# A change to a kernel

A Trainium2 kernel in raw Bass. Each change is traced through the code before it is run; then its result is given, and at the end why.

## The inputs

From the reference program:

~~~python
D_MODEL = 1024
BATCH = 1
SEQ = 512
DEPTH = 2
HEAD_DIM = 64
ROPE_DIM = HEAD_DIM // 4
ROPE_THETA = 500000.0
Q_BLOCK = 128
LN_EPS = 1e-5
DIFF_HEADS = 4
NSA_HEADS = 8
NSA_KV_HEADS = 2
NSA_CMP_LEN = 32
NSA_CMP_STRIDE = 16
NSA_CMP_HIDDEN = 256
NSA_SEL_LEN = 64
NSA_TOPK = 8
NSA_WINDOW = 512
NSA_Q_BLOCK = 64
NSA_N_BRANCH = 3
NSA_BIG = 1e4
NEG = -1e30
FOX_HEADS = D_MODEL // HEAD_DIM
FOX_WIDTH = FOX_HEADS * HEAD_DIM
D_FF = 4 * D_MODEL
ALPHA = (2 * DEPTH) ** 0.25
BETA = (8 * DEPTH) ** -0.25
N_EVEN = (DEPTH + 1) // 2
N_ODD = DEPTH // 2
DIFF_QK = DIFF_HEADS * 2 * HEAD_DIM
DIFF_V = DIFF_HEADS * 2 * HEAD_DIM
NSA_Q = NSA_HEADS * HEAD_DIM
NSA_KV = NSA_KV_HEADS * HEAD_DIM
EVEN_SPLITS = (DIFF_QK, DIFF_QK, DIFF_V, NSA_Q, NSA_KV, NSA_KV, NSA_KV, NSA_KV, NSA_KV, NSA_KV, NSA_HEADS * NSA_N_BRANCH)
EVEN_COLS = sum(EVEN_SPLITS)
EVEN_MIX = DIFF_V + NSA_Q
ODD_SPLITS = (FOX_WIDTH, FOX_WIDTH, FOX_WIDTH, FOX_HEADS)
ODD_COLS = sum(ODD_SPLITS)
DEPTH_2 = 1
def setup_inputs(seed=0):
    out = dict(first_inputs(seed))
    for name, value in second_inputs(seed + 1).items():
        if name != "x":
            out[name + "_2"] = value
    return out
def setup_inputs(seed=0):
    import zlib
    import numpy as np
    out = dict(_drawn_inputs(seed))
    spreads = {}
    factors = {'diff_subln': 23.651,
     'nsa_pe': 30.325,
     'nsa_cmp_b1': 56.516,
     'ctx_2': 8.0,
     'c_ctx_2': 8.0,
     'b_ada_2': 4.245,
     'ssd_conv_b_2': 8.0,
     'ssd_dt_bias_2': 3.251,
     'ssd_d_2': 35.161,
     'ssd_norm_w_2': 4.602,
     'pool_scale_2': 8.0,
     'ln1_b_2': 2.776,
     'ffn_conv_b_2': 8.0,
     'ln2_b_2': 2.852,
     'nsa_cmp_w1': 2.95}
    for name, (base, spread) in spreads.items():
        noise = np.random.default_rng([zlib.crc32(name.encode()), seed]).standard_normal(out[name].shape)
        drawn = base * np.exp(spread * noise) if base else spread * noise
        out[name] = __import__('jax').numpy.asarray(drawn.astype(out[name].dtype))
    for name, factor in factors.items():
        out[name] = (out[name] * factor).astype(out[name].dtype)
    return out
~~~

## The kernel

This version passes the check below. Parts that the changes do not touch are left out, as marked.

~~~python
import math
from contextlib import ExitStack
import numpy as np
import concourse.bass as bass
from concourse import mybir
F32 = mybir.dt.float32
F32R = mybir.dt.float32r
ALU = mybir.AluOpType
ACT = mybir.ActivationFunctionType
AX = mybir.AxisListType
P = 128
D = 1024
S = 512
TT = S // P
KT = D // P
# ... lines 16 to 33 left out
def shape_constants():
# ... lines 35 to 48 left out
    cc, cs = rope(np.concatenate([cmp_end, cmp_end]))
# ... lines 50 to 75 left out
    scale = 1.0 / math.sqrt(S * HD)
# ... lines 77 to 93 left out
        self.total, self.base, self.before, self.own = {}, {}, {}, {}
    def add(self, stage, **counts):
        self.before[stage] = dict(self.total)
# ... lines 97 to 104 left out
def build(nc, A, out, debug=None):
    where = A["where"]
    st = Stages()
# ... lines 108 to 126 left out
    SLAB = {"cmp": (0, 2), "dft": (3, 1)}
# ... lines 128 to 169 left out
    with ctx:
        def sb(name, shape):
            return ctx.enter_context(nc.sbuf_tensor(name + "_sb", shape, F32))
        def pb(name):
            return ctx.enter_context(nc.psum_tensor(name, [P, 512], F32))
        def sem(name):
            return ctx.enter_context(nc.semaphore(name))
        X = sb("X", [P, TT, D])
        with ExitStack() as overlay:
            Hh, Hl, Wh, Wl, XTh, XTl, _, KSr, tabr = (overlay.enter_context(nc.sbuf_tensor(name, shape, F32R)) for name, shape in (
# ... lines 180 to 182 left out
        wide = sb("wide", [P, 32, S])
# ... lines 184 to 186 left out
        kb = sb("kb", [P, 2, S])
        XT = sb("XT", [P, KT, S])
        ring = sb("ring", [P, 2, 4096])
        KS4 = sb("KS4", [P, 4, S])
# ... lines 191 to 212 left out
        ones = sb("ones", [P, P])
# ... lines 214 to 216 left out
        bd = sb("bd", [P, 2, 256])
        poolw = sb("poolw", [P, 2, P])
        tks = sb("tks", [P, 160])
        ncs = sb("ncs", [P, TT, 16])
        ecs = sb("ecs", [P, TT, 16])
# ... lines 222 to 232 left out
        G = [pb(f"G{i}") for i in range(4)]
        TR = [pb(f"TR{i}") for i in range(2)]
# ... lines 235 to 248 left out
        quarters = sem("slab_quarters_used")
# ... lines 250 to 316 left out
        s_two = sem("vector_steps_second")
        s_twoa = sem("scalar_steps_second")
        s_twop = sem("tensor_steps_second")
        s_twog = sem("gpsimd_steps_second")
        s_twod = sem("second_inputs_in")
# ... lines 322 to 329 left out
        def slab(s):
            return ring[:, s % 2, :].rearrange("p (k c) -> p k c", k=KT)
# ... lines 332 to 341 left out
        def high_split(act, stage, n, i=0, first=False):
# ... lines 343 to 347 left out
            nc.scalar.activation(Wh[:, n % 4, c], raw_quarter(Q)[:, c], ACT.Copy).then_inc(w_hi, 1)
        def low_split(eng, tt_, stage, n, i=0):
# ... lines 350 to 352 left out
            tt_(out=Wl[:, n % 4, c], in0=raw_quarter(Q)[:, c], in1=Wh[:, n % 4, c], op=ALU.subtract).then_inc(w_lo, 1)
# ... lines 354 to 366 left out
        def col(name, n=0, rows_=P):
            return cols2[0:rows_, C2[name] + n:C2[name] + n + 1]
        def tiles(a, b):
            return wide[:, a:b, :].rearrange("p a b -> p (a b)")
        xbcT, Z, Btok = wide[:, 0:8, :], wide[:, 11:15, :], wide[:, 15, :]
        CX = tiles(8, 11).rearrange("p (a b) -> p a b", b=CTX)
        STATE = wide[:, 8:10, :]
        CT = KS4[:, :, :].rearrange("p a (b n) -> p (a b) n", n=CTX)
        CTh, CTl = (Hl[:, a:a + 4, :].rearrange("p a (b n) -> p (a b) n", n=CTX) for a in (0, 4))
        fnetT, CXT = wide[:, 16:18, :], wide[:, 18:20, :]
        ctok = KS4[:, :, :].rearrange("p (t a) n -> p t (a n)", t=2)
# ... lines 378 to 384 stand in the diff
            return KS4[:, 2 * (t % 2) + h, :] if stage == "x4" else wide[:, 2 * t + h, :]
        X_HIGH = {"x4": 32, "x5": 40}
        FEATURES2 = [4, 5, 6, 7, 0, 1, 2, 3]
        gbc = KS4[:, :, :].rearrange("p a b -> p (a b)")
        SCF = SC[:, :, :, :].rearrange("p a b c -> p (a b c)")
        PAD_L = 528
        PTF = PT[:, :, :].rearrange("p a b -> p (a b)")
        PB, D1, D2 = (x[:, n:n + 2 * PAD_L].rearrange("p (a b) -> p a b", a=2) for x, n in ((SCF, 1024), (SCF, 1024 + 2 * PAD_L), (PTF, 0)))
        D8 = PTF[:, 2 * PAD_L:3 * PAD_L]
        R = kb
# ... lines 395 to 491 left out
        def stage_high(act, n):
# ... lines 493 to 496 left out
            for x, src in ((0, QT), (2, KTT)):
                nc.scalar.activation(staged(n)[:, x, :], src[:, n, :], ACT.Copy).then_inc(staged_hi, 1)
        def fox_scalar(act):
# ... lines 500 to 507 left out
            def scale(n):
                act.wait_ge(pair_rec, 4 * n + 4)
                for e in range(2):
                    p = pair_scores(n, e, 3)
                    nc.scalar.activation(p, p, ACT.Copy, scale=rsp[:, n % 2, 3, e:e + 1]).then_inc(pair_scaled_act, 1)
            def mixed_high(n):
# ... lines 514 to 516 left out
                nc.scalar.activation(mixed(n)[0], OB[n % 2][:, :], ACT.Copy).then_inc(mix_hi, 1)
# ... lines 518 to 530 left out
        def fox_vector(dve):
# ... lines 532 to 552 left out
            def mixed_low(n):
# ... lines 554 to 557 left out
                nc.vector.tensor_tensor(out=lo, in0=OB[n % 2][:, :], in1=hi, op=ALU.subtract).then_inc(mix_lo, 1)
# ... lines 559 to 581 left out
        def fox_gpsimd(gp):
            def stage_low(n):
                if n >= N_FOX:
                    return
                for x, src in ((0, QT), (2, KTT)):
                    gp.wait_ge(staged_hi, 2 * n + x // 2 + 1)
                    nc.gpsimd.tensor_tensor(out=staged(n)[:, x + 1, :], in0=src[:, n, :], in1=staged(n)[:, x, :],
                                            op=ALU.subtract).then_inc(staged_lo, 1)
# ... lines 590 to 761 left out
        def even_high(act, items):
            for j in items:
# ... lines 764 to 766 left out
                nc.scalar.activation(buf[:, at, :], src, ACT.Copy).then_inc(even_staged_hi, 1)
        def even_scalar(act, between):
# ... lines 769 to 776 left out
            def scale(n):
                act.wait_ge(even_rec, inverts_until(n, 2))
                for e in range(2):
                    p = pair_scores(n, e, 3)
                    nc.scalar.activation(p, p, ACT.Copy, scale=rsp[:, n % 2, 3, e:e + 1]).then_inc(even_scaled_act, 1)
            def use(n):
# ... lines 783 to 785 left out
                if n < N_DIFF:
                    nc.scalar.activation(wide[:, n, :], even_bank(n)[:, :], ACT.Copy).then_inc(even_used, 1)
# ... lines 788 to 790 left out
                elif slot_of(n)[1]:
                    nc.scalar.activation(mixed(4 + slot_of(n)[0])[0], even_bank(n)[:, :], ACT.Copy).then_inc(even_mix_hi, 1)
            def normed_high(i):
                act.wait_ge(even_normed, i + 1)
                nc.scalar.activation(mixed(i)[0], wide[:, 8 + i, :], ACT.Copy).then_inc(even_normed_hi, 1)
# ... lines 796 to 819 left out
        def even_vector(dve, between):
# ... lines 821 to 859 left out
            def copy(n, k):
# ... lines 861 to 863 left out
                if t == "cmp":
                    nc.vector.tensor_copy(wide[0:HD, 28 + es, :], TR[at % 2][0:HD, :]).then_inc(even_copied, 1)
# ... lines 866 to 876 left out
            def mixed_low(i):
                dve.wait_ge(even_mix_hi, i + 1)
                hi, lo = mixed(4 + i)
                nc.vector.tensor_tensor(out=lo, in0=OB[i % 2][:, :], in1=hi, op=ALU.subtract).then_inc(even_mix_lo, 1)
# ... lines 881 to 926 left out
        def even_gpsimd(gp):
            tt = nc.gpsimd.tensor_tensor
            def stage_low(items):
                for j in items:
                    buf, at, src, _ = STAGING[j]
                    gp.wait_ge(even_staged_hi, j + 1)
                    tt(out=buf[:, at + 1, :], in0=src, in1=buf[:, at, :], op=ALU.subtract).then_inc(even_staged_lo, 1)
# ... lines 934 to 940 left out
            def normed_low(i):
                gp.wait_ge(even_normed_hi, i + 1)
                hi, lo = mixed(i)
                tt(out=lo, in0=wide[:, 8 + i, :], in1=hi, op=ALU.subtract).then_inc(even_normed_lo, 1)
# ... lines 945 to 961 left out
            def do(self, name, ins):
                assert self.names[self.next] == name, (name, self.names[self.next])
                self.next += 1
                ins.then_inc(self.sem, 1)
            def of(self, name):
                return self.place[name]
# ... lines 968 to 973 left out
        def conv_order(first, second):
            out_ = []
            for m in range(9):
                for k, w in CONV:
                    if k == m:
                        out_ += [x.format(w=w, m=m) for x in first]
                for k, w in CONV:
# ... lines 981 to 1009 stand in the diff
            return xbcT[:, m, :] if w == "l" else CX[:, m, :]
        def TH(w, m):
            return wide[:, 24 + m % 2, :] if w == "l" else wide[:, 26, (m % 2) * CTX:(m % 2 + 1) * CTX]
        def DGB(b):
            return wide[:, 4 + b // 4, (b % 4) * P:(b % 4 + 1) * P]
        def DFB(h):
            return (kb[:, 0, :], kb[:, 1, :]) if h % 2 == 0 else (XT[:, 0, :], XT[:, 1, :])
        def diagonal(m):
            a = m[:, 0, 0:P]
            return bass.AP(tensor=a.tensor, offset=a.offset, ap=[list(a.ap[0]), [S + P, TT], [1, P]])
        def modulated_low(eng, tt_, stage, t):
            for h in range(2):
                eng.wait_ge(xt_hi, X_HIGH[stage] + 2 * t + h + 1)
                x = [y[:, 4 * h:4 * h + 4, t * P:(t + 1) * P] for y in (XTl, XTh)]
                tt_(out=x[0], in0=modulated(stage, t, h).rearrange("p (b c) -> p b c", b=4), in1=x[1], op=ALU.subtract).then_inc(tr_out, 1)
        def gpsimd_second(gp, gain_bias):
            tt = nc.gpsimd.tensor_tensor
            gp.wait_ge(ada_steps, 128)
            gp.dma_start(ctok, A["ctx_2"].rearrange("o (t p) d -> p (o t) d", p=P)).then_inc(s_ctx, 16)
            gp.dma_start(dch, A["dft_ch"]).then_inc(s_twod, 16)
            gp.dma_start(fw.rearrange("p (g d) -> p g d", g=4), A["fnet_w_2"].rearrange("o g c d -> c (o g) d")).then_inc(s_twod, 16)
            gp.dma_start(drow[:, :], A["ssd_d_2"].partition_broadcast(P).rearrange("p o h -> p (o h)")).then_inc(s_twod, 16)
            gp.wait_ge(s_two, V2.of("pwz"))
            for g in range(4):
                r = (g % 2) * HD
                gp.dma_start(poolw[r:r + HD, g // 2, r:r + HD], A["pool_w_2"][0, g, :, :]).then_inc(s_twod, 16)
            for h in range(2):
                b = slice(4 * h, 4 * h + 4)
                gp.wait_ge(s_twoa, A2.of(f"cth{h}"))
# ... lines 1039 to 1047 left out
            gp.wait_ge(s_twoa, A2.of("po1"))
            G2.do("d2", tt(out=D1[:, :, 0:526], in0=PB[:, :, 0:526], in1=PB[:, :, 1:527], op=ALU.add))
            gp.wait_ge(s_twog, G2.of("d2"))
            G2.do("d4", tt(out=D2[:, :, 0:524], in0=D1[:, :, 0:524], in1=D1[:, :, 2:526], op=ALU.add))
            gp.wait_ge(s_twog, G2.of("d4"))
            G2.do("d8", tt(out=D8[:, 0:520], in0=D2[:, 1, 0:520], in1=D2[:, 1, 4:524], op=ALU.add))
            gp.wait_ge(s_twog, G2.of("d8"))
            G2.do("d16", tt(out=D1[:, 1, 0:S], in0=D8[:, 0:S], in1=D8[:, 8:S + 8], op=ALU.add))
            gp.wait_ge(s_twog, G2.of("d16"))
# ... lines 1057 to 1060 left out
            gp.wait_ge(s_twog, G2.of("m3"))
            G2.do("sub", tt(out=R[:, :, :], in0=R[:, :, :], in1=PB[:, :, 8:8 + S], op=ALU.subtract))
            for t in range(TT):
                gp.wait_ge(s_two, V2.of(f"xb{t}"))
                G2.do(f"sd{t}", tt(out=XS[:, t, :].rearrange("p (h d) -> p h d", h=8), in0=XS[:, t, :].rearrange("p (h d) -> p h d", h=8),
                                   in1=drow[:, :].unsqueeze(2).to_broadcast([P, 8, HD]), op=ALU.mult))
            for t in range(TT):
                gp.wait_ge(s_two, V2.of(f"yo1{t}c"))
                gp.wait_ge(s_twog, G2.of(f"sd{t}"))
                G2.do(f"sy{t}", tt(out=Y[:, t, :], in0=Y[:, t, :], in1=XS[:, t, :], op=ALU.add))
            gp.wait_ge(s_twop, P2.of("yo13"))
# ... lines 1072 to 1075 left out
            gp.wait_ge(s_twop, P2.of("y6"))
            gp.wait_ge(s_twoa, A2.of("ed7"))
            for n in range(4):
                low_split(gp, tt, "out2", n)
            gp.wait_ge(s_twop, P2.of("y7"))
# ... lines 1081 to 1096 left out
            def low_hidden(p):
                if 0 <= p < 22:
                    gp.wait_ge(hid_hi, h0 + p + 1)
                    y = SUMS[2 * (p % 2)].rearrange("p (a n) -> p a n", a=2)
                    tt(out=hidden_both(HALF[1], p), in0=y, in1=hidden_both(HALF[0], p), op=ALU.subtract).then_inc(hidden, 1)
# ... lines 1102 to 1112 left out
        def tensor_second(pe, stage_start, slab_wait, token_slab, token_slab_by_tile, normalized, first_quarters):
            mm_, tr_ = nc.tensor.matmul, nc.tensor.transpose
# ... lines 1115 to 1125 left out
            pe.wait_ge(s_twog, G2.of("ctl1"))
# ... lines 1127 to 1139 left out
            for n in range(2, 11):
                if 4 <= n < 7:
                    pe.wait_ge(s_two, V2.of(("c0b", "c2b", "c2b")[n - 4]))
                    pe.wait_ge(s_twoa, A2.of("dtl"))
                    context_product(n)
                if n >= 6:
                    pe.wait_ge(s_two, V2.of(f"l{n - 5}b"))
                main_product(n).then_inc(quarters, 1)
            token_slab("w_in", 11, G, lambda t: None)
            pe.wait_ge(s_two, V2.of("l6b"))
            main_product(15).then_inc(quarters, 1)
            pe.wait_ge(s_two, V2.of("l7b"))
            main_product(16).then_inc(quarters, 4)
            pe.wait_ge(s_twoa, A2.of("fn1"))
            pe.wait_ge(s_twod, 112)
            for cs in range(2):
                m = mm_(TR[0][:, cs * 256:(cs + 1) * 256], lhsT=dch[:, cs, :], rhs=fw, start=True, stop=True)
            P2.do("bdp", m)
            pe.wait_ge(s_two, V2.of("wc"))
            for n in range(10):
                src = DA[:, n * P:(n + 1) * P] if n < 4 else DT[:, (n - 4) * P:(n - 3) * P] if n < 8 else CF[:, S + (n - 8) * P:S + (n - 7) * P]
                m = tr_(OB[1][:, n * 16:(n + 1) * 16], src, ident[0:16, 0:16])
            P2.do("tks", m)
            pe.wait_ge(s_two, V2.of("bd7"))
            for t in range(TT):
                pe.wait_ge(s_twoa, A2.of("z3h"))
# ... lines 1166 to 1199 stand in the diff
                for t in range(2):
                    m = mm_(OB[g][:, :], lhsT=Btok[:, (2 * t + g) * P:(2 * t + g + 1) * P], rhs=XW[:, 2 * t + g, :], start=(t == 0), stop=(t == 1))
                P2.do(f"st{g}", m)
# ... lines 1203 to 1211 stand in the diff
            pe.wait_ge(s_twoa, A2.of("st1"))
            for g in range(2):
                for t in range(TT):
                    if g or t >= 2:
                        pe.wait_ge(s_two, V2.of(f"yo{g if t >= 2 else 0}{(t - 2) % 4}b"))
                    P2.do(f"yo{g}{t}", mm_(TR[t % 2][:, :], lhsT=xbcT[:, 6 + g, t * P:(t + 1) * P], rhs=STATE[:, g, :], start=True, stop=True))
            def decay_rows(h):
                if h >= 2:
                    pe.wait_ge(s_two, V2.of(f"db{h - 2}"))
                    pe.wait_ge(s_twoa, A2.of(f"of{h - 2}"))
                else:
                    pe.wait_ge(s_twoa, A2.of("g13"))
                for x in range(2):
                    m = mm_(G[2 * (h % 2) + x][:, :], lhsT=ident[0:16, 8 * x + h:8 * x + h + 1].to_broadcast([16, P]), rhs=DA[:, 0:S],
                            start=True, stop=True)
# ... lines 1227 to 1232 stand in the diff
                pe.wait_ge(s_two, V2.of(f"dr{h}"))
                if h >= 2:
                    pe.wait_ge(s_two, V2.of(f"ya{h - 2}"))
                M = MB[h % 2]
                c = slice(h // 2 * P, (h // 2 + 1) * P)
                for t in range(TT):
                    T_ = slice(t * P, (t + 1) * P)
                    terms = [(M[:, j, T_], (XF if j < t else XB)[:, j, c]) for j in range(TT) if j != t]
                    terms += [(DFB(h)[0][:, T_], XF[:, t, c]), (DFB(h)[1][:, T_], XB[:, t, c])]
# ... lines 1242 to 1257 stand in the diff
                    if b >= 2:
                        pe.wait_ge(s_twoa, A2.of(f"ym{b - 2}"))
                        pe.wait_ge(s_two, V2.of(f"yml{b - 2}"))
                    for t in range(TT):
                        m = tr_(TR[b % 2][:, t * P:(t + 1) * P], Y[:, t, b * P:(b + 1) * P], ident)
                    P2.do(f"ym{b}", m)
                pe.wait_ge(s_two, V2.of("yml3"))
            def feature(n):
                return XTh[:, FEATURES2[n], :], XTl[:, FEATURES2[n], :]
            stage_start("out2")
            pe.wait_ge(s_two, V2.of("db7"))
            pe.wait_ge(s_twoa, A2.of("of7"))
# ... lines 1270 to 1303 left out
        def scalar_second(act, normalize):
            ac = nc.scalar.activation
            def modulated_high(stage, t):
                base, val = st(stage, "tr"), X_HIGH[stage] - X_HIGH["x4"]
                scale0, shift0 = (8, 0) if stage == "x4" else (32, 24)
                for h in range(2):
                    act.wait_ge(tr_ready, base + 2 * t + h + 1)
                    if stage == "x4" and t == 0:
                        act.wait_ge(s_twog, G2.of("ctl1"))
# ... lines 1313 to 1320 left out
                    ac(XTh[:, 4 * h:4 * h + 4, t * P:(t + 1) * P], y.rearrange("p (b c) -> p b c", b=4),
                       ACT.Copy).then_inc(xt_hi, 1)
# ... lines 1323 to 1332 left out
            act.wait_ge(s_two, V2.of("mod3"))
# ... lines 1334 to 1346 left out
            act.wait_ge(s_twop, P2.of("cx1"))
# ... lines 1348 to 1352 left out
            def conv_tanh(m, w):
                act.wait_ge(s_two, V2.of(f"{w}{m}b"))
                if m >= 2:
                    act.wait_ge(s_two, V2.of(f"{w}{m - 2}s"))
                A2.do(f"{w}{m}t", ac(TH(w, m), XBC(w, m), ACT.Tanh))
            act.wait_ge(s_two, V2.of("halfw"))
            for m in range(9):
# ... lines 1360 to 1362 left out
                for k, w in CONV:
                    if k == m:
                        if w == "c":
                            act.wait_ge(s_twop, P2.of(f"cx{3 if m < 2 else m + 1}"))
                            if m == 2:
                                act.wait_ge(s_two, V2.of("c1b"))
# ... lines 1369 to 1379 left out
            act.wait_ge(s_two, V2.of("dabs"))
            A2.do("dexp", ac(DA, DA, ACT.Exp, scale=-1.0))
            act.wait_ge(s_twoa, A2.of("dexp"))
# ... lines 1383 to 1386 left out
            act.wait_ge(s_two, V2.of("tt1"))
            A2.do("wexp", ac(CF[:, S:S + CTX], DA[:, S:S + CTX], ACT.Exp, scale=-1.0, bias=nega[:, 3:4]))
            high_split(act, "w_in", 17)
            for t in range(TT):
                tile_wait(act, "w_in", 11, 0, t)
                A2.do(f"z{t}h", ac(Z[:, t, :], G[t][:, :], ACT.Copy, scale=0.5))
                act.wait_ge(s_twoa, A2.of(f"z{t}h"))
                act.wait_ge(s_two, V2.of("l7s") if t < 2 else V2.of(f"z{t - 2}"))
                A2.do(f"z{t}t", ac(wide[:, 24 + t % 2, :], Z[:, t, :], ACT.Tanh))
            high_split(act, "w_in", 18)
            high_split(act, "w_in", 19)
            act.wait_ge(s_twog, G2.of("pz"))
            for i in range(2):
                act.wait_ge(quarters, q0 + 16 + i)
                A2.do(f"po{i}", ac(PB[:, i, 8:8 + S], main_bank(15 + i)[:, :], ACT.Copy))
# ... lines 1402 to 1410 stand in the diff
                act.wait_ge(s_twop, P2.of(f"xt{t}"))
                A2.do(f"xt{t}", ac(XS[:, t, :], G[t][:, :], ACT.Copy))
            for t in range(2):
                act.wait_ge(s_twop, P2.of(f"ct{t}"))
# ... lines 1415 to 1423 stand in the diff
            act.wait_ge(s_twog, G2.of("sub"))
            for g in range(2):
                for j in range(TT):
                    act.wait_ge(s_twop, P2.of(f"g{g}{j}"))
                    A2.do(f"g{g}{j}", ac(SC[:, g, j, :], G[j][:, :], ACT.Copy))
            for h in range(8):
                act.wait_ge(s_two, V2.of(f"db{h}"))
                if h >= 2:
                    act.wait_ge(s_twop, P2.of(f"y{h - 2}"))
                elif h == 1:
                    act.wait_ge(s_twop, P2.of("st1"))
                M = MB[h % 2]
                for j in range(TT):
                    if j:
                        m = ac(M[:, j, 0:j * P], G[2 * (h % 2) + 1][:, 0:j * P], ACT.Exp, bias=ncs[:, j, 8 + h:9 + h])
                    if j < 3:
                        m = ac(M[:, j, (j + 1) * P:S], G[2 * (h % 2)][:, (j + 1) * P:S], ACT.Exp, bias=ncs[:, j, h:h + 1])
# ... lines 1441 to 1450 stand in the diff
            for g in range(2):
                act.wait_ge(s_two, V2.of(f"si{g}"))
                A2.do(f"ss{g}", ac(ys[:, 2, :, g], ys[:, 0, :, g], ACT.Sqrt))
            high_split(act, "out2", 4)
            high_split(act, "out2", 5)
            for b in range(4):
                act.wait_ge(s_twop, P2.of(f"ym{b}"))
                A2.do(f"ym{b}", ac(XTh[:, b, :], TR[b % 2][:, :], ACT.Copy, scale=col("norm", b)))
# ... lines 1459 to 1470 left out
            def centre(m):
# ... lines 1472 to 1475 left out
                ac(SUMS[m % 4], G[m % 4][:, :], ACT.Identity, scale=cols2[:, f + 4:f + 5], bias=cols2[:, f + 9:f + 10]).then_inc(act_out, 1)
            def gelu(p):
                if 0 <= p < 22:
                    act.wait_ge(conv_steps, 16 * (p + 1))
                    y = SUMS[2 * (p % 2) + 1]
                    ac(y, y, ACT.Gelu_apprx_tanh).then_inc(gelu_done, 1)
            def high_hidden(p):
                if 0 <= p < 22:
# ... lines 1484 to 1486 left out
                    ac(hidden_both(HALF[0], p), SUMS[2 * (p % 2)].rearrange("p (a n) -> p a n", a=2), ACT.Copy).then_inc(hid_hi, 1)
# ... lines 1488 to 1506 left out
        def vector_second(dve, down_wait, layer_norm, first_half):
            tt, ts, stt = nc.vector.tensor_tensor, nc.vector.tensor_scalar, nc.vector.scalar_tensor_tensor
            def own(name):
                dve.wait_ge(s_two, V2.of(name))
            modulated_low(dve, tt, "x4", 3)
            own("halfw")
            for m in range(9):
                for k, w in CONV:
                    if k == m:
# ... lines 1516 to 1518 left out
                        dve.wait_ge(s_twoa, A2.of(f"{w}{m}f"))
# ... lines 1520 to 1522 left out
                for k, w in CONV:
                    if k == m - 1:
                        y = XBC(w, k)
                        dve.wait_ge(s_twoa, A2.of(f"{w}{k}t"))
                        V2.do(f"{w}{k}s", stt(out=y, in0=TH(w, k), scalar=1.0, in1=y, op0=ALU.add, op1=ALU.mult))
            dve.wait_ge(s_twoa, A2.of("dtl"))
# ... lines 1529 to 1533 left out
            dve.wait_ge(s_twoa, A2.of("dln"))
# ... lines 1535 to 1554 left out
            dve.wait_ge(s_twoa, A2.of("wexp"))
            V2.do("wc", tt(out=CF[:, S:S + CTX], in0=CF[:, S:S + CTX], in1=DT[:, S:S + CTX], op=ALU.mult))
            dve.wait_ge(s_twop, P2.of("bdp"))
            own("bdz")
            for n in range(8):
                cs, g = n // 4, n % 4
                r = (g % 2) * HD
                V2.do(f"bd{n}", nc.vector.tensor_copy(bd[r:r + HD, g // 2, cs * P + r:cs * P + r + HD],
                                                      TR[0][r:r + HD, cs * 256 + g * HD:cs * 256 + (g + 1) * HD]))
            for t in range(TT):
                dve.wait_ge(s_twoa, A2.of(f"z{t}t"))
                V2.do(f"z{t}", stt(out=Z[:, t, :], in0=wide[:, 24 + t % 2, :], scalar=1.0, in1=Z[:, t, :], op0=ALU.add, op1=ALU.mult))
            dve.wait_ge(s_twop, P2.of("tks"))
# ... lines 1568 to 1576 stand in the diff
                return ap.rearrange("p (h d) -> p h d", h=n)
            def over(ap, n, d):
                return ap.unsqueeze(2).to_broadcast([P, n, d])
            for n in range(8):
                t, g, x = n // 4, (n // 2) % 2, n % 2
# ... lines 1582 to 1591 stand in the diff
                for t in range(TT):
                    dve.wait_ge(s_twoa, A2.of(f"xt{t}"))
                    V2.do(f"x{'fb'[x]}{t}", tt(out=heads_(dst[:, t, :], 8), in0=heads_(XS[:, t, :], 8),
                                              in1=over(dtt[:, t, 8 * x:8 * x + 8], 8, HD), op=ALU.mult))
            dve.wait_ge(s_twoa, A2.of("ecs"))
            for g in range(2):
                for t in range(TT):
                    dve.wait_ge(s_twop, P2.of(f"yo{g}{t}"))
                    y = heads_(Y[:, t, g * 256:(g + 1) * 256])
                    if g or t:
                        own(f"yo{g if t else g - 1}{(t - 1) % 4}c")
                    V2.do(f"yo{g}{t}a", tt(out=y, in0=heads_(TR[t % 2][:, 0:256]), in1=over(ecs[:, t, 4 * g:4 * g + 4], 4, HD), op=ALU.mult))
                    V2.do(f"yo{g}{t}b", tt(out=heads_(ogf[:, 0:256]), in0=heads_(TR[t % 2][:, 256:512]), in1=over(ecs[:, t, 8 + 4 * g:12 + 4 * g], 4, HD), op=ALU.mult))
                    own(f"yo{g}{t}b")
                    V2.do(f"yo{g}{t}c", tt(out=y, in0=y, in1=heads_(ogf[:, 0:256]), op=ALU.add))
            def head_out(h):
                y = Y[:, :, h * HD:(h + 1) * HD]
                dve.wait_ge(s_twop, P2.of(f"y{h}"))
                if h == 0:
                    dve.wait_ge(s_twog, G2.of("sy3"))
                V2.do(f"ya{h}", tt(out=y, in0=y, in1=OB[h % 2][:, :].rearrange("p (t d) -> p t d", t=TT)[:, :, (h % 2) * HD:(h % 2 + 1) * HD], op=ALU.add))
            def diagonal_exponents(h):
                q = [qb[:, h % 2, :].rearrange("p (a b) -> p a b", a=TT), ogf.rearrange("p (a b) -> p a b", a=TT)]
                dve.wait_ge(s_twop, P2.of(f"rw{h}"))
                own(f"dm{h - 1}" if h else "yo13c")
                if h >= 2:
                    dve.wait_ge(s_twoa, A2.of(f"ed{h - 2}"))
# ... lines 1619 to 1642 left out
            for h in range(8):
                if h < 7:
                    diagonal_exponents(h + 1)
                M = MB[h % 2]
                dve.wait_ge(s_twoa, A2.of(f"ed{h}"))
                V2.do(f"mm{h}", tt(out=M[:, :, :], in0=M[:, :, :], in1=SC[:, h // 4, :, :], op=ALU.mult))
                own(f"mm{h}")
                if h >= 2:
                    dve.wait_ge(s_twop, P2.of(f"y{h - 2}"))
                for x, (name, mask) in enumerate((("df", "upper"), ("dr", "lower"))):
                    V2.do(f"{name}{h}", tt(out=DFB(h)[x].rearrange("p (a b) -> p a b", a=TT), in0=diagonal(M),
# ... lines 1654 to 1659 stand in the diff
            for x in ("sz", "sq", "sr", "sv", "si"):
                norm_step(x + "1")
            for g in range(2):
                y = Y[:, :, g * 256:(g + 1) * 256]
                dve.wait_ge(s_twoa, A2.of(f"ss{g}"))
                V2.do(f"sn{g}", tt(out=y, in0=y, in1=over(ys[:, 2, :, g], 4, 256), op=ALU.mult))
            for b in range(4):
                dve.wait_ge(s_twoa, A2.of(f"ym{b}"))
                V2.do(f"yml{b}", stt(out=XTl[:, b, :], in0=TR[b % 2][:, :], scalar=col("norm", b), in1=XTh[:, b, :],
                                     op0=ALU.mult, op1=ALU.subtract))
            def gated_residual(x, ps, g, at, alpha=ALPHA_2):
# ... lines 1671 to 1673 left out
                stt(out=x, in0=x, scalar=alpha, in1=ogf, op0=ALU.mult, op1=ALU.add).then_inc(dve_out, 1)
# ... lines 1675 to 1682 left out
            for m in range(0, 44, 2):
                for x, tap in enumerate((0, 1, 2, 3, 5, 6, 7, 8)):
                    for e in range(2):
# ... lines 1686 to 1689 left out
                        dr, dc = tap // 3 - 1, tap % 3 - 1
# ... lines 1691 to 1695 left out
                        stt(out=y, in0=ps, scalar=cols2[:, f:f + 1], in1=y, op0=ALU.mult, op1=ALU.add).then_inc(conv_steps, 1)
# ... lines 1697 to 1713 left out
        def _(sp):
# ... lines 1715 to 1733 left out
            def rope_partners(r):
# ... lines 1735 to 1740 left out
                for a in (0, 8, HD, HD + 8):
                    b = a + 8 if a % HD == 0 else a - 8
                    sp.dma_start(wide[b:b + 8, 30 + r % 2, :], wide[a:a + 8, 24 + r % 2, :]).then_inc(rope_moved[r % 2], 16)
# ... lines 1744 to 1753 left out
            for j in range(2):
                for g in range(2):
                    src = KTT[g * HD:(g + 1) * HD, 4 + j, :]
                    sp.dma_start(KS4[0:HD, 2 * j + g, :], src).then_inc(cmp_in, 16)
                    sp.dma_start(KS4[HD:P, 2 * j + g, 0:S - 1], src[:, 1:S]).then_inc(cmp_in, 16)
# ... lines 1759 to 1774 left out
            sp.dma_start(ring[:, 1, :], A["slabs"][SLAB["dft"][0]]).then_inc(slab_in[1], 16)
# ... lines 1776 to 1785 left out
        def _(gp):
# ... lines 1787 to 1796 left out
            nc.gpsimd.memset(wide[:, 30:32, :], 0.0).then_inc(rope_zeroed, 1)
# ... lines 1798 to 1844 left out
        def _(pe):
            def slab_wait(s, pairs=0):
                pe.wait_ge(slab_in[s % 2], pairs * 16 + 16 * (s // 2 + 1))
# ... lines 1848 to 2013 left out
            def cmp_hidden(j):
                pe.wait_ge(s_small, SMALL["windows"] + j + 1)
                slab_wait(SLAB["cmp"][0] + j)
# ... lines 2017 to 2068 left out
            tensor_second(pe, stage_start, slab_wait, token_slab, token_slab_by_tile, normalized, first_quarters)
        @block.scalar
        def _(act):
# ... lines 2072 to 2092 left out
            def split_copy(stage, t):
                base = st(stage, "tr")
                for h in range(2):
                    act.wait_ge(tr_ready, base + 2 * t + h + 1)
                    nc.scalar.activation(XTh[:, 4 * h:4 * h + 4, t * P:(t + 1) * P], turn_bank(t, h)[:, :].rearrange("p (b c) -> p b c", b=4),
                                         ACT.Copy).then_inc(xt_hi, 1)
# ... lines 2099 to 2121 left out
            def modulate_context():
                act.wait_ge(s_two, V2.of("mod3"))
# ... lines 2124 to 2162 left out
            for g in range(24):
# ... lines 2164 to 2182 left out
                nc.scalar.activation(dst_ap, G[g % 4][:, 0:dst_ap.free_size()], ACT.Copy, scale=scale).then_inc(act_out, 1)
# ... lines 2184 to 2554 left out
        quarters = [(first + 2 * (j // 2), 1 - j % 2 if j < 14 else j % 2) for j in range(16)] if first == 0 else \
# ... lines 2556 to 2629 left out
~~~

## The check

Each version is built for the chip and then run in the instruction-level simulator with its race detector on. The run must end, and the outputs must be finite and agree with the reference within bounds. A version can fail by a data race, a semaphore race, a deadlock, NaN or inf, wrong values, a read of memory that it has not written, or a refusal by the build. The simulator fills memory that was never written with NaN and refuses most reads of bytes that still belong to an earlier tile.

## Change 1, to the kernel above

~~~diff
--- before.py
+++ after.py
@@ -378,7 +378,7 @@
         XW = wide[:, 20:24, :]
         Hn = O
         Hn1 = wide[:, 0:8, :].rearrange("p (t h) n -> p t (h n)", t=TT)
-        XS, Y, FAB = wide[:, 24:28, :], wide[:, 28:32, :], wide[:, 28:32, :]
+        XS, Y, FAB = wide[:, 24:28, :], wide[:, 28:32, :], KS4[:, :, :]
         XF, XB = wide[:, 0:4, :], wide[:, 16:20, :]
         MB = [PT, wide[:, 20:24, :]]
         def modulated(stage, t, h):
@@ -981,29 +981,31 @@
                     if k == m - 1:
                         out_ += [x.format(w=w, m=m - 1) for x in second]
             return out_
+        LOW_AT = {1: ["yfl0", "yfl1"], 3: ["ypl0", "ypl1"]}
+        READ_AT = {1: ["yf0", "yf1"], 2: ["yp0", "yp1"], 5: ["gb0", "gb1"], 7: ["gb2", "gb3"]}
         NORM_AT = {4: ["sz0"], 5: ["sq0"], 6: ["sr0"], 7: ["sv0", "si0"]}
         V2 = Steps(s_two, names(
             "mod1", "mod2", "mod3", "halfw", "bdz", "pwz",
             conv_order(["{w}{m}a", "{w}{m}b"], ["{w}{m}s"]),
             "dneg", "dabs", "dmax", "dt", "nega", "dA", "cf", "cfc", "rv", "rvc", "c0", "cs", "tt0", "tt1", "wc",
-            [f"bd{n}" for n in range(8)], [f"z{t}" for t in range(4)], "tks", "ncs", "yfl0", "yfl1", [f"xw{n}" for n in range(8)], "ypl0", "ypl1",
+            [f"bd{n}" for n in range(8)], [f"z{t}" for t in range(4)], "tks", "ncs", [f"xw{n}" for n in range(8)],
             [f"xf{t}" for t in range(4)], [f"xb{t}" for t in range(4)],
             [f"yo{g}{t}{x}" for g in range(2) for t in range(4) for x in "abc"],
             "da0", "db0", "dm0", [x for h in range(8) for x in ([f"da{h+1}", f"db{h+1}", f"dm{h+1}"] if h < 7 else [])
-                                  + [f"mm{h}", f"df{h}", f"dr{h}"] + ([f"ya{h-1}"] if h else []) + NORM_AT.get(h, [])], "ya7",
+                                  + [f"mm{h}", f"df{h}", f"dr{h}"] + ([f"ya{h-1}"] if h else []) + LOW_AT.get(h, []) + NORM_AT.get(h, [])], "ya7",
             [f"{x}1" for x in ("sz", "sq", "sr", "sv", "si")], "sn0", "sn1",
             [f"yml{b}" for b in range(4)]))
         A2 = Steps(s_twoa, names(
             "cth0", "cth1", "dtc", "dtl", conv_order(["{w}{m}f"], ["{w}{m}t"]),
             "fn0", "alog", "dexp", "dln", "fn1", "wexp",
-            [f"z{t}{x}" for t in range(4) for x in "ht"], "po0", "po1", [f"fab{t}" for t in range(4)], "yf0", "yf1", "ecs",
-            [f"xt{t}" for t in range(4)], "ct0", "ct1", "bt", "yp0", "yp1", "st0", "st1", [f"g{g}{j}" for g in range(2) for j in range(4)],
-            [x for h in range(8) for x in [f"of{h}", f"ed{h}"] + ([f"gb{h - 1}", f"gb{h}"] if h in (1, 3) else [])], "ss0", "ss1", [f"ym{b}" for b in range(4)]))
+            [f"z{t}{x}" for t in range(4) for x in "ht"], "po0", "po1", [f"fab{t}" for t in range(4)], "ecs",
+            [f"xt{t}" for t in range(4)], "ct0", "ct1", "bt", "st0", "st1", [f"g{g}{j}" for g in range(2) for j in range(4)],
+            [x for h in range(8) for x in [f"of{h}", f"ed{h}"] + READ_AT.get(h, [])], "ss0", "ss1", [f"ym{b}" for b in range(4)]))
         P2 = Steps(s_twop, names(
             [f"cx{n}" for n in range(7)], "bdp", "tks", [f"fab{t}" for t in range(4)],
-            [f"xt{t}" for t in range(4)], "ct0", "ct1", "bt", "yp0", "yp1", "st0", "st1",
+            [f"xt{t}" for t in range(4)], "ct0", "ct1", "bt", "st0", "st1",
             [f"g{g}{j}" for g in range(2) for j in range(4)], [f"yo{g}{t}" for g in range(2) for t in range(4)],
-            "rw0", "rw1", [x for h in range(8) for x in ([f"rw{h+2}"] if h < 6 else []) + [f"y{h}"] + ([f"gb{h}", f"gb{h + 1}"] if h in (0, 2) else [])], [f"ym{b}" for b in range(4)]))
+            "rw0", "rw1", [x for h in range(8) for x in ([f"rw{h+2}"] if h < 6 else []) + [f"y{h}"] + {1: ["yp0", "yp1"], 3: ["gb0", "gb1"], 5: ["gb2", "gb3"]}.get(h, [])], [f"ym{b}" for b in range(4)]))
         G2 = Steps(s_twog, names("ctl0", "ctl1", "pz", "d2", "d4", "d8", "d16", "m0", "m1", "m2", "m3", "sub",
             [f"sd{t}" for t in range(4)], [f"sy{t}" for t in range(4)], "db0", "db1"))
         def XBC(w, m):
@@ -1166,34 +1168,20 @@
                 for ft in range(2):
                     m = mm_(G[t][:, ft * 256:(ft + 1) * 256], lhsT=fnetT[:, ft, t * P:(t + 1) * P], rhs=bd[:, ft, :], start=True, stop=True)
                 P2.do(f"fab{t}", m)
-            sd = SLAB["dft"][0]
-            slab_wait(sd)
-            for ft in range(2):
-                for n in range(8):
-                    cs, t = n // 4, n % 4
-                    pe.wait_ge(s_twoa, A2.of("fab3"))
-                    m = mm_(TR[ft][:, :], lhsT=FAB[:, t, ft * 256 + cs * P:ft * 256 + (cs + 1) * P], rhs=slab(sd)[:, n, :],
-                            start=(n == 0), stop=(n == 7))
-                m.then_inc(quarters, 2)
             pe.wait_ge(s_two, V2.of("l7s"))
             for t in range(TT):
+                pe.wait_ge(s_twoa, A2.of(f"fab{t}"))
                 for b in range(4):
                     m = tr_(G[t][:, b * P:(b + 1) * P], xbcT[:, b, t * P:(t + 1) * P], ident)
                 P2.do(f"xt{t}", m)
             for t in range(2):
-                pe.wait_ge(s_twoa, A2.of(f"yf{t}"))
-                pe.wait_ge(s_two, V2.of(f"yfl{t}"))
+                pe.wait_ge(s_twoa, A2.of("fab3"))
                 for b in range(4):
                     m = tr_(TR[t][:, b * P:(b + 1) * P], CX[:, b, t * P:(t + 1) * P], ident)
                 P2.do(f"ct{t}", m)
             for n in range(4):
                 m = tr_(OB[0][:, n * P:(n + 1) * P], CX[:, 4 + n % 2, (n // 2) * P:(n // 2 + 1) * P], ident)
             P2.do("bt", m)
-            pe.wait_ge(s_twog, G2.of("sub"))
-            pe.wait_ge(s_twod, 112)
-            for i in range(2):
-                pe.wait_ge(s_twoa, A2.of(f"xt{i}"))
-                P2.do(f"yp{i}", mm_(G[i][:, :], lhsT=poolw[:, i, :], rhs=R[:, i, :], start=True, stop=True))
             pe.wait_ge(s_two, V2.of("xw7"))
             pe.wait_ge(s_twoa, A2.of("bt"))
             for g in range(2):
@@ -1203,9 +1191,7 @@
             for g in range(2):
                 for j in range(TT):
                     if g == 0:
-                        pe.wait_ge(s_twoa, A2.of(f"yp{j}" if j < 2 else f"xt{j}"))
-                        if j < 2:
-                            pe.wait_ge(s_two, V2.of(f"ypl{j}"))
+                        pe.wait_ge(s_twoa, A2.of(f"xt{j}"))
                     else:
                         pe.wait_ge(s_twoa, A2.of(f"g0{j}"))
                     P2.do(f"g{g}{j}", mm_(G[j][:, :], lhsT=xbcT[:, 4 + g, j * P:(j + 1) * P], rhs=xbcT[:, 6 + g, :], start=True, stop=True))
@@ -1227,6 +1213,28 @@
                 P2.do(f"rw{h}", m)
             decay_rows(0)
             decay_rows(1)
+            pe.wait_ge(s_two, V2.of("yo13b"))
+            sd = SLAB["dft"][0]
+            slab_wait(sd)
+            for ft in range(2):
+                for n in range(8):
+                    cs, t = n // 4, n % 4
+                    pe.wait_ge(s_twoa, A2.of("fab3"))
+                    m = mm_(TR[ft][:, :], lhsT=FAB[:, t, ft * 256 + cs * P:ft * 256 + (cs + 1) * P], rhs=slab(sd)[:, n, :],
+                            start=(n == 0), stop=(n == 7))
+                m.then_inc(quarters, 2)
+            def pooled():
+                pe.wait_ge(s_twog, G2.of("sub"))
+                for i in range(2):
+                    pe.wait_ge(s_two, V2.of(f"yfl{i}"))
+                    P2.do(f"yp{i}", mm_(TR[i][:, :], lhsT=poolw[:, i, :], rhs=R[:, i, :], start=True, stop=True))
+            def gate_rows(q):
+                pe.wait_ge(s_twog, G2.of(f"db{q // 2}"))
+                pe.wait_ge(s_two, V2.of(f"ypl{q % 2}"))
+                pe.wait_ge(s_twoa, A2.of(f"gb{q - 2}" if q >= 2 else f"yp{q}"))
+                for n in range(4):
+                    m = mm_(TR[q % 2][:, n * P:(n + 1) * P], lhsT=ones[:, :], rhs=DGB(4 * q + n), start=True, stop=True)
+                P2.do(f"gb{q}", m)
             for h in range(8):
                 if h < 6:
                     decay_rows(h + 2)
@@ -1242,16 +1250,11 @@
                     for n, (a, b) in enumerate(terms):
                         m = mm_(OB[h % 2][:, t * P:(t + 1) * P], lhsT=a, rhs=b, start=(n == 0), stop=(n == len(terms) - 1))
                 P2.do(f"y{h}", m)
-                if h in (0, 2):
-                    for q in (h, h + 1):
-                        pe.wait_ge(s_twog, G2.of(f"db{h // 2}"))
-                        if h:
-                            pe.wait_ge(s_twoa, A2.of(f"gb{q - 2}"))
-                        else:
-                            pe.wait_ge(s_two, V2.of("yo13b"))
-                        for n in range(4):
-                            m = mm_(TR[q % 2][:, n * P:(n + 1) * P], lhsT=ones[:, :], rhs=DGB(4 * q + n), start=True, stop=True)
-                        P2.do(f"gb{q}", m)
+                if h == 1:
+                    pooled()
+                elif h in (3, 5):
+                    gate_rows(h - 3)
+                    gate_rows(h - 2)
             def turn_normed():
                 for b in range(4):
                     pe.wait_ge(s_two, V2.of(f"sn{b // 2}"))
@@ -1402,9 +1405,6 @@
             for t in range(TT):
                 act.wait_ge(s_twop, P2.of(f"fab{t}"))
                 A2.do(f"fab{t}", ac(FAB[:, t, :], G[t][:, :], ACT.Copy))
-            for ft in range(2):
-                act.wait_ge(quarters, st("dft", "quarters") + 2 * ft + 2)
-                A2.do(f"yf{ft}", ac(XTh[:, 4 + ft, :], TR[ft][:, :], ACT.Copy))
             act.wait_ge(s_two, V2.of("tks"))
             A2.do("ecs", ac(ecs[:, :, :].rearrange("p a b -> p (a b)"), tks[:, 0:64], ACT.Exp))
             for t in range(TT):
@@ -1415,9 +1415,6 @@
                 A2.do(f"ct{t}", ac(CXT[:, t, :], TR[t][:, :], ACT.Copy))
             act.wait_ge(s_twop, P2.of("bt"))
             A2.do("bt", ac(Btok, OB[0][:, :], ACT.Copy))
-            for i in range(2):
-                act.wait_ge(s_twop, P2.of(f"yp{i}"))
-                A2.do(f"yp{i}", ac(XTh[:, 6 + i, :], G[i][:, :], ACT.Copy, scale=col("pool", i)))
             for g in range(2):
                 act.wait_ge(s_twop, P2.of(f"st{g}"))
                 A2.do(f"st{g}", ac(STATE[:, g, :], OB[g][:, :], ACT.Copy))
@@ -1441,10 +1438,18 @@
                 A2.do(f"of{h}", m)
                 act.wait_ge(s_two, V2.of(f"dm{h}"))
                 A2.do(f"ed{h}", ac(diagonal(M), qb[:, h % 2, :].rearrange("p (a b) -> p a b", a=TT), ACT.Exp))
-                if h in (1, 3):
-                    for q in (h - 1, h):
-                        act.wait_ge(s_twop, P2.of(f"gb{q}"))
-                        A2.do(f"gb{q}", ac(gbc[:, q * 512:(q + 1) * 512], TR[q % 2][:, :], ACT.Copy))
+                for name in READ_AT.get(h, ()):
+                    x, i = name[:2], int(name[2])
+                    if x == "yf":
+                        act.wait_ge(quarters, st("dft", "quarters") + 2 * i + 2)
+                        m = ac(XTh[:, 4 + i, :], TR[i][:, :], ACT.Copy)
+                    elif x == "yp":
+                        act.wait_ge(s_twop, P2.of(name))
+                        m = ac(XTh[:, 6 + i, :], TR[i][:, :], ACT.Copy, scale=col("pool", i))
+                    else:
+                        act.wait_ge(s_twop, P2.of(name))
+                        m = ac(gbc[:, i * 512:(i + 1) * 512], TR[i % 2][:, :], ACT.Copy)
+                    A2.do(name, m)
             for n in range(4):
                 act.wait_ge(s_two, V2.of("mm3" if n < 2 else "mm7"))
                 high_split(act, "out2", n)
@@ -1568,9 +1573,6 @@
             V2.do("tks", nc.vector.tensor_copy(tks[:, :], OB[1][:, 0:160]))
             own("tks")
             V2.do("ncs", ts(ncs[:, :, :].rearrange("p a b -> p (a b)"), tks[:, 0:64], -1.0, None, ALU.mult))
-            for ft in range(2):
-                dve.wait_ge(s_twoa, A2.of(f"yf{ft}"))
-                V2.do(f"yfl{ft}", tt(out=XTl[:, 4 + ft, :], in0=TR[ft][:, :], in1=XTh[:, 4 + ft, :], op=ALU.subtract))
             dtt = tks[:, 64:128].rearrange("p (t n) -> p t n", t=TT)
             wct = tks[:, 128:160].rearrange("p (t n) -> p t n", t=2)
             def heads_(ap, n=4):
@@ -1582,10 +1584,6 @@
                 dve.wait_ge(s_twoa, A2.of(f"ct{t}"))
                 V2.do(f"xw{n}", tt(out=heads_(XW[:, 2 * t + g, x * 256:(x + 1) * 256]), in0=heads_(CXT[:, t, g * 256:(g + 1) * 256]),
                                    in1=over(wct[:, t, 8 * x + 4 * g:8 * x + 4 * g + 4], 4, HD), op=ALU.mult))
-            for i in range(2):
-                dve.wait_ge(s_twoa, A2.of(f"yp{i}"))
-                V2.do(f"ypl{i}", stt(out=XTl[:, 6 + i, :], in0=G[i][:, :], scalar=col("pool", i), in1=XTh[:, 6 + i, :],
-                                     op0=ALU.mult, op1=ALU.subtract))
             own("xw7")
             dve.wait_ge(s_twoa, A2.of("fab3"))
             for x, dst in ((0, XF), (1, XB)):
@@ -1654,6 +1652,14 @@
                                            in1=tab(mask).unsqueeze(1).to_broadcast([P, TT, P]), op=ALU.mult))
                 if h:
                     head_out(h - 1)
+                for name in LOW_AT.get(h, ()):
+                    i = int(name[3])
+                    dve.wait_ge(s_twoa, A2.of(name[:2] + name[3]))
+                    if name[:2] == "yf":
+                        V2.do(name, tt(out=XTl[:, 4 + i, :], in0=TR[i][:, :], in1=XTh[:, 4 + i, :], op=ALU.subtract))
+                    else:
+                        V2.do(name, stt(out=XTl[:, 6 + i, :], in0=TR[i][:, :], scalar=col("pool", i), in1=XTh[:, 6 + i, :],
+                                        op0=ALU.mult, op1=ALU.subtract))
                 for name in NORM_AT.get(h, ()):
                     norm_step(name)
             head_out(7)
~~~

### Trace

1. The diff, hunk by hunk.
   - Aliases: `FAB` moves from `wide[:, 28:32, :]` to `KS4[:, :, :]`.
   - Step lists: `LOW_AT` and `READ_AT` are new. The names `yfl`, `ypl`, `yf`, `yp`, `gb` move in V2, A2 and P2.
   - Tensor, early part: the DFT product (TR, `quarters`) and the pool product (G[0], G[1]) leave. `xt{t}` now waits `fab{t}`, `ct{t}` waits `fab3`, and `g0{j}` waits `xt{j}`.
   - Tensor, late part: the DFT product runs after `decay_rows(1)`. `pooled()` runs after y1 into TR, and `gate_rows` after y3 and y5 into TR.
   - Scalar: the reads of TR move into the head loop through `READ_AT`.
   - Vector: the low parts move into the head loop through `LOW_AT`.

2. FAB in KS4. Is KS4 still in use when `fab0` writes it? Its last tenants before that are `ctok`, `CT` and the x4 `modulated` tiles. The tensor engine starts `fab` only after `V2.of("bd7")`. The vector engine's `modulated_low(dve, tt, "x4", 3)` precedes that in its queue, and `main_product` on x4 data precedes it on the tensor engine. The context products also precede it. The helper bodies are left out, but the printed order places these consumers earlier. The next tenant is `gbc`. Its first write, `gb0`, waits `P2.of("gb0")`, and those matmuls follow every FAB read on the tensor engine, whose matmuls complete in program order. Closed by that wait.

3. G banks. `xt{t}` overwrites G[t], which holds the fab product, and now waits `A2.of(f"fab{t}")`. `g0{j}` overwrites G[j] after `xt{j}` has been read. With `yp` gone from G, no other reader remains there. Closed.

4. TR banks up to the DFT. `ct0` and `ct1` follow `bd7`, so TR[0] is free. For TR[1], the old code's DFT wrote it even earlier, behind the same wait on `fab3`. `yo00` follows `A2.of("st1")`, a count that includes `ct1`. The moved DFT waits `V2.of("yo13b")`. TR[0]'s last reader is `yo12b` and TR[1]'s is `yo13b`, so both are covered. Closed.

5. DFT slab. `slab_wait(sd)` with sd = 3 waits `slab_in[1]` >= 32 and reads `ring[:, 1, :]`. The two increments of `quarters` by 2 keep their place after `main_product(16)` and before out2, so the count sequence is unchanged. The refill lines on the sync queue are left out.

6. Step names against code order, heads 1, 2, 3 and last.
   - Vector, h=1: `mm1, df1, dr1, ya0, yfl0, yfl1`, as listed. At h=3: `..., ya2, ypl0, ypl1`. At h=4 `sz0` follows `ya3`.
   - Scalar, h=1: `of1, ed1, yf0, yf1`. At h=2: `yp0, yp1`. At 5 and 7: `gb0, gb1` and `gb2, gb3`.
   - Tensor: `y1, yp0, yp1`; `y3, gb0, gb1`; `y5, gb2, gb3`; and h=6, 7 add nothing.
   - All match, so the builder's name assertion holds.

7. Is there a cycle? After y1 the tensor engine waits `yfl1`. The vector engine gives it in head 1 after `ya0` (needs y0) and after `A2.of("yf1")`, which needs only `ed1` and the DFT. The scalar engine's `yp` at h=2 follows `ed2`, which needs `dm2`; that needs `rw2`, issued before y0. `ypl` at h=3 needs `yp`. The gates after y3 need `ypl`, issued within vector head 3, and `yp`. Gate 2 after y5 needs `gb0`, read after `ed5`. No cycle.

8. Now the operands of the moved pool product. `pooled()` reads `rhs=R[:, i, :]`, and the alias line is `R = kb`. Who else writes kb between `sub` and the new place? `DFB(h)` returns `(kb[:, 0, :], kb[:, 1, :]) if h % 2 == 0`. Vector head 0 therefore writes `df0` over `R[:, 0, :]` and `dr0` over `R[:, 1, :]`; head 2 writes them again.
   - Old order: `yp` ran before the head loop, and the vector engine's `ypl1`, behind scalar `yp1`, preceded `df0`. The read of R was thus finished before kb was reused.
   - New order: `yp0` follows y1 on the tensor engine and waits `yfl0`, which lies after `df0`, `dr0` in V2. The only wait concerning R's contents is `G2.of("sub")`, which is satisfied much earlier; the scalar engine waits for `sub` before its g copies. So `yp` multiplies head 0's masked diagonal, or head 2's, instead of the pooled rows. Those bytes have been written, so this is neither NaN nor an unwritten read.

9. Is the same read also ordered against head 2's writes? The vector engine before `df2` runs `diagonal_exponents(3)`, needing `rw3` (issued before y1) and `ed1`. It then waits `ed2`, `mm2` and `P2.of("y0")`, the h-2 wait.
   - P2's order is `rw3, y1, yp0, yp1, rw4, y2`; y0 lies below `yp0`, so that wait does not cover it.
   - Could `ed2` carry the order? The scalar engine at h=2 does `of2`, then `ed2`, and only then the `READ_AT[2]` wait for `yp0`. No.
   - In the other direction, `yp0` waits `yfl0` and `yfl1`, both from vector head 1, before `df2`. Nothing makes `yp0` wait for `df2`.
   - So the tensor read of `kb[:, 0, :]` and the vector write `df2` have no order, and likewise `yp1` with `dr2` on `kb[:, 1, :]`. The Trainium skill's architecture overview describes the engines as independent processors ordered only by semaphores, so unsynchronised access to one memory is a real hazard.

10. Remaining places. TR from the DFT to pool: `yp{i}` waits `yfl{i}`, the last reader of TR[i]. Gates 0 and 1 wait `ypl{q}` and `yp{q}`; gates 2 and 3 wait `gb{q-2}`. `ym0` follows `sn0`, which follows `ss0` on the scalar engine, after `gb3`. `XTh` features 4 to 7 are filled before out2, which waits later steps. Could `y0` itself be harmed? Its DFB(0) is read before `yp` and written after `sub`. No.

11. Weighing. Two faults share one cause: pool rows in kb are read after kb has become the head diagonals. The values are wrong on every schedule, but they would show only at the final comparison. The unordered pair `yp0` read against `df2` write exists in the wait graph on every schedule, and the race detector meets it during the run, in head 2. The forecast is a data race on kb, with wrong values behind it.

Verdict before the run: it fails with a data race (chance of passing: 3 in 100).

### Result

The version failed with a data race.

~~~text
RaceCondition: Single-core race (core 0)
WRITE(kb_sb) without proper synchronization with prior op READ(kb_sb) which is PE instruction #7090, but this WRITE is only synchronized with PE instructions through #7069.
Prior Instruction I-8474 :  PE Matmult wait:S[vector_steps_second]>=134 out=[dt.float32@TR0_set:[[512, 128], [1, 512]]] in=[dt.float32@kb_sb_set:[[1024, 128], [1, 512]], dt.float32@poolw_sb_set:[[256, 128], [1, 128]]] start_tensor_calc=True stop_tensor_calc=True tile_size=(128, 128) tile_position=(0, 0)  update:S[tensor_steps_second]++1
Current Instruction I-16230 : DVE TensorTensor wait:S[tensor_steps_second]>=42 out=[dt.float32@kb_sb_set:[[1024, 128], [1, 512]]] in=[dt.float32@PT_sb_set:[[2048, 128], [640, 4], [1, 128]], dt.float32@table_sb_set+2292:[[3444, 128], [0, 4], [1, 128]]] op=AluOpType.mult  update:S[vector_steps_second]++1
~~~

## Trying a fix

Step 8 names the line at fault and step 9 the race: the message's prior read of `kb_sb` with `poolw_sb` into `TR0` is `yp0`, the later DVE write is `df2`, whose count 42 stops below `yp0`. This repair finishes both pool reads before `df0`, so pool and DFT trade places.

~~~diff
--- before.py
+++ after.py
@@ -982,6 +982,6 @@
                         out_ += [x.format(w=w, m=m - 1) for x in second]
             return out_
-        LOW_AT = {1: ["yfl0", "yfl1"], 3: ["ypl0", "ypl1"]}
-        READ_AT = {1: ["yf0", "yf1"], 2: ["yp0", "yp1"], 5: ["gb0", "gb1"], 7: ["gb2", "gb3"]}
+        LOW_AT = {1: ["ypl0", "ypl1"], 3: ["yfl0", "yfl1"]}
+        READ_AT = {1: ["yp0", "yp1"], 2: ["yf0", "yf1"], 5: ["gb0", "gb1"], 7: ["gb2", "gb3"]}
         NORM_AT = {4: ["sz0"], 5: ["sq0"], 6: ["sr0"], 7: ["sv0", "si0"]}
         V2 = Steps(s_two, names(
@@ -1006,5 +1006,5 @@
             [f"xt{t}" for t in range(4)], "ct0", "ct1", "bt", "st0", "st1",
             [f"g{g}{j}" for g in range(2) for j in range(4)], [f"yo{g}{t}" for g in range(2) for t in range(4)],
-            "rw0", "rw1", [x for h in range(8) for x in ([f"rw{h+2}"] if h < 6 else []) + [f"y{h}"] + {1: ["yp0", "yp1"], 3: ["gb0", "gb1"], 5: ["gb2", "gb3"]}.get(h, [])], [f"ym{b}" for b in range(4)]))
+            "yp0", "yp1", "rw0", "rw1", [x for h in range(8) for x in ([f"rw{h+2}"] if h < 6 else []) + [f"y{h}"] + {3: ["gb0", "gb1"], 5: ["gb2", "gb3"]}.get(h, [])], [f"ym{b}" for b in range(4)]))
         G2 = Steps(s_twog, names("ctl0", "ctl1", "pz", "d2", "d4", "d8", "d16", "m0", "m1", "m2", "m3", "sub",
             [f"sd{t}" for t in range(4)], [f"sy{t}" for t in range(4)], "db0", "db1"))
@@ -1212,25 +1212,25 @@
                             start=True, stop=True)
                 P2.do(f"rw{h}", m)
+            pe.wait_ge(s_twog, G2.of("sub"))
+            pe.wait_ge(s_two, V2.of("yo13b"))
+            for i in range(2):
+                P2.do(f"yp{i}", mm_(TR[i][:, :], lhsT=poolw[:, i, :], rhs=R[:, i, :], start=True, stop=True))
             decay_rows(0)
             decay_rows(1)
-            pe.wait_ge(s_two, V2.of("yo13b"))
-            sd = SLAB["dft"][0]
-            slab_wait(sd)
-            for ft in range(2):
-                for n in range(8):
-                    cs, t = n // 4, n % 4
-                    pe.wait_ge(s_twoa, A2.of("fab3"))
-                    m = mm_(TR[ft][:, :], lhsT=FAB[:, t, ft * 256 + cs * P:ft * 256 + (cs + 1) * P], rhs=slab(sd)[:, n, :],
-                            start=(n == 0), stop=(n == 7))
-                m.then_inc(quarters, 2)
-            def pooled():
-                pe.wait_ge(s_twog, G2.of("sub"))
-                for i in range(2):
-                    pe.wait_ge(s_two, V2.of(f"yfl{i}"))
-                    P2.do(f"yp{i}", mm_(TR[i][:, :], lhsT=poolw[:, i, :], rhs=R[:, i, :], start=True, stop=True))
+            def transformed():
+                sd = SLAB["dft"][0]
+                slab_wait(sd)
+                for ft in range(2):
+                    pe.wait_ge(s_two, V2.of(f"ypl{ft}"))
+                    for n in range(8):
+                        cs, t = n // 4, n % 4
+                        pe.wait_ge(s_twoa, A2.of("fab3"))
+                        m = mm_(TR[ft][:, :], lhsT=FAB[:, t, ft * 256 + cs * P:ft * 256 + (cs + 1) * P], rhs=slab(sd)[:, n, :],
+                                start=(n == 0), stop=(n == 7))
+                    m.then_inc(quarters, 2)
             def gate_rows(q):
                 pe.wait_ge(s_twog, G2.of(f"db{q // 2}"))
-                pe.wait_ge(s_two, V2.of(f"ypl{q % 2}"))
-                pe.wait_ge(s_twoa, A2.of(f"gb{q - 2}" if q >= 2 else f"yp{q}"))
+                pe.wait_ge(s_two, V2.of(f"yfl{q % 2}"))
+                pe.wait_ge(s_twoa, A2.of(f"gb{q - 2}" if q >= 2 else f"yf{q}"))
                 for n in range(4):
                     m = mm_(TR[q % 2][:, n * P:(n + 1) * P], lhsT=ones[:, :], rhs=DGB(4 * q + n), start=True, stop=True)
@@ -1252,5 +1252,5 @@
                 P2.do(f"y{h}", m)
                 if h == 1:
-                    pooled()
+                    transformed()
                 elif h in (3, 5):
                     gate_rows(h - 3)
~~~

The vector engine waits for `rw0` before `df0`, and that count now includes `yp0` and `yp1`, so both reads of `R` finish first. `ypl` frees TR for the DFT and `yfl` frees it for the gates; FAB stays in KS4 until `gb0`. All three step lists follow the code order, and `quarters` keeps its increment order. The left-out slab refills and any left-out waits on these names are the remaining risk, a small one. Chance of passing: 88 in 100.

The patched version passed the check.

The run confirms that with `yp0` and `yp1` ahead of `rw0`, and the DFT product after `y1`, no race, deadlock or wrong value remains in the simulator; the patched version was not run on a chip. The patch cures the fault. It finishes both pool reads before `df0`, which is more than the repair had to do: with `R` and the even heads' `DFB` both left in kb, `yp0` has to finish before `df0`, and `yp1` before `dr0`. It gives up the pool product's place in the head loop, though not its move to TR. That the left-out slab refills bear the later DFT is shown only by the pass.

## Why change 1 failed

The rule, from the message and the code: a write must be ordered after an earlier read of the same bytes by another engine, through a wait on that read's step or a later one of its engine, or through a chain of waits that leads back to it. In the original kernel `yp` ran before the heads, and the vector engine's `ypl1`, which waits for `yp1`, preceded `df0`. A chip would be harmed too: by the code's waits `yp0` reads head 0's or head 2's diagonal, and the Trainium skill's architecture overview calls unsynchronised access a real hazard.

The trace in hindsight. The forecast was right. Step 9 decided it, since the `y0` wait lies below `yp0` in P2, and step 8 gave the cause. Step 8's second fault, `R` overwritten by head 0 before `yp`, was not run by itself; the patched version leaves no room for it, as both reads of `R` come before `df0`.

Steps 2 and 5 rested in part on left-out lines: the earlier KS4 tenants and the slab refill. The patched version keeps FAB in KS4 and moves the DFT later still, and it passed, so neither place fails in the simulator there.

One detail of step 9 is false: `yp0` waits only for `yfl0` (the 134 in the message); `yfl1` is the wait of `yp1`, which comes after it. The verdict does not rest on it.

To carry over. When a matmul is moved later in a kernel, look up every alias of its inputs (here `R = kb` and `DFB`). Check that the move does not pass a write that replaces the bytes it needs, and that each later writer of those bytes is ordered after its step, by the count it waits for or by a chain of waits.
